# A change to a kernel

A Trainium2 kernel in raw Bass. Each change is traced through the code before it is run; then its result is given, and at the end why.

## The inputs

From the reference program:

~~~python
D_MODEL = 1024
BATCH = 1
SEQ = 256
DEPTH = 2
N_MIXERS = 2
N_CONV_LAYERS = (DEPTH + 1) // 2
N_MLA_LAYERS = DEPTH // 2
N_DENSE_LAYERS = (DEPTH + 1) // 2
N_MOE_LAYERS = DEPTH // 2
CONV_WIDTH = 3
N_HEADS = 8
QK_NOPE_DIM = 128
QK_ROPE_DIM = 64
QK_HEAD_DIM = QK_NOPE_DIM + QK_ROPE_DIM
V_HEAD_DIM = 128
Q_LORA_RANK = 384
KV_LORA_RANK = 256
ROPE_THETA = 10000.0
Q_BLOCK = 128
D_FF_DENSE = 2816
N_EXPERTS = 8
TOP_K = 2
D_FF_EXPERT = 2048
EPS = 1e-6
N_A_LAYERS = (DEPTH + N_MIXERS - 1) // N_MIXERS
N_B_LAYERS = DEPTH // N_MIXERS
ATTN_HEAD_DIM = 128
ATTN_HEADS = D_MODEL // ATTN_HEAD_DIM
MOBA_BLOCK = 256
MOBA_TOPK = 3
Q_CHUNK = 128
SSM_EXPAND = 2
SSM_D_INNER = SSM_EXPAND * D_MODEL
SSM_HEAD_DIM = 64
SSM_HEADS = SSM_D_INNER // SSM_HEAD_DIM
SSM_GROUPS = 8
SSM_HEADS_PER_GROUP = SSM_HEADS // SSM_GROUPS
SSM_STATE = 128
SSM_CONV = 4
SSM_CHUNK = 128
SSM_CONV_DIM = SSM_D_INNER + 2 * SSM_GROUPS * SSM_STATE
D_FF = 2816
_drawn_inputs = setup_inputs
def setup_inputs(seed=0):
    out = dict(first_inputs(seed))
    for name, value in second_inputs(seed + 1).items():
        if name != "x":
            out[name + "_2"] = value
    return out
def setup_inputs(seed=0):
    import zlib
    import numpy as np
    out = dict(_drawn_inputs(seed))
    spreads = {}
    factors = {'mla_q_a_norm': 8.0,
     'mla_kv_a_norm': 5.093,
     'mla_q_norm': 8.0,
     'mla_k_norm': 6.369,
     'attn_q_norm_2': 5.921,
     'attn_k_norm_2': 6.226,
     'ssm_conv_b_2': 3.164,
     'ffn2_norm_2': 5.463,
     'ssm_d_2': 2.784,
     'ssm_norm_2': 10.627}
    for name, (base, spread) in spreads.items():
        noise = np.random.default_rng([zlib.crc32(name.encode()), seed]).standard_normal(out[name].shape)
        drawn = base * np.exp(spread * noise) if base else spread * noise
        out[name] = __import__('jax').numpy.asarray(drawn.astype(out[name].dtype))
    for name, factor in factors.items():
        out[name] = (out[name] * factor).astype(out[name].dtype)
    return out
~~~

## The kernel

This version passes the check below. Parts that the changes do not touch are left out, as marked.

~~~python
import itertools
import numpy as np
import concourse.bass as bass
from concourse import mybir
from concourse.alu_op_type import AluOpType as ALU
from contextlib import ExitStack
F32 = mybir.dt.float32
F32R = mybir.dt.float32r
I32 = mybir.dt.int32
ACT = mybir.ActivationFunctionType
AX = mybir.AxisListType
P = 128
SEQ = 256
NT = SEQ // P
# ... lines 15 to 32 left out
SSM_HEADS = 32
SSM_HEAD = 64
GROUPS = 8
PER_GROUP = SSM_HEADS // GROUPS
# ... lines 37 to 42 left out
def program(nc, a, out):
    ctx = ExitStack()
    with ctx:
        def sb(name, shape, dt=F32):
            return ctx.enter_context(nc.sbuf_tensor(name, shape, dt))
        def sem(name):
            return ctx.enter_context(nc.semaphore(name))
# ... lines 50 to 61 left out
        hT_hi = sb("hT_hi", [P, 2 * SEQ], F32R)
        hT_lo = sb("hT_lo", [P, 2 * SEQ], F32R)
# ... lines 64 to 68 left out
        ident = sb("ident", [P, P])
# ... lines 70 to 75 left out
        aux = sb("aux", [P, 1408])
# ... lines 77 to 80 left out
        ident_r = sb("ident_r", [P, P], F32R)
        later_r = sb("later_r", [P, P], F32R)
# ... lines 83 to 95 left out
        gu = ctx.enter_context(nc.psum_tensor("gu", [P, 2, 512], F32))
# ... lines 97 to 141 left out
        def stage(kind, slabs=0, tp=0, hi=0, x=0, chunk=0, norm=0, **kw):
# ... lines 143 to 146 left out
        def ffn_stage(C, scale, experts=1, gates=None):
# ... lines 148 to 238 left out
        for before, f, after in zip([None] + stages[:-1], stages, stages[1:] + [None]):
# ... lines 240 to 244 left out
        for f, after in zip(stages, stages[3:]):
# ... lines 246 to 259 left out
        def small(n, at=0):
            return silu_g[:, :, :].rearrange("p t n -> p (t n)")[:, at:at + n]
# ... lines 262 to 291 left out
        ssm_x = area(0, 4096).rearrange("p (t n) -> p t n", t=NT)
        ssm_bc = area(4096, 4096).rearrange("p (b n) -> p b n", b=16)
        ssm_z = area(8192, 4096).rearrange("p (t n) -> p t n", t=NT)
        cv_x = [aux[:, 512 * n:512 * n + 512] for n in range(2)]
        si_x = [aux2[:, 0:512], area(12288, 512)]
# ... lines 297 to 303 stand in the diff
        b_tok = aux[:, 1280:1408]
        xdt_buf = [area(12288, 256), area(12544, 256)]
        xdecay, state = aux2[:, 0:256], aux2[:, 256:512]
        ssm_const, ssm_rows, dt_ready, dt_e, a_ready, a_rate, cum_full, cum_neg, cum_exp = [sem(n) for n in (
# ... lines 308 to 322 stand in the diff
        inv_freq = area(7168, 96)
        pos_int = area(7296, 4).bitcast(I32).rearrange("p (w t) -> p w t", w=2)
        pos_f = area(7312, 4).rearrange("p (w t) -> p w t", w=2)
        ang = area(7328, 3 * 192).rearrange("p (a n) -> p a n", a=3)
        MB_ORDER = [(0, 0), (1, 0), (0, 1), (1, 1), (2, 0), (2, 1)]
# ... lines 328 to 331 left out
        def mb_bank(c, t):
            return gu[:, t] if c == 0 else acc[:, 2 * ((c + 1) % 2) + t]
# ... lines 334 to 418 left out
        def _(pool):
# ... lines 420 to 437 left out
            for name in ("mla_q_norm", "mla_k_norm", "attn_q_norm_2", "attn_k_norm_2"):
                n = a[name].shape[-1]
                pool.dma_start(gains[:, at:at + n], a[name].broadcast_to([P, n])).then_inc(gains_loaded, 16)
                at += n
            pool.dma_start(inv_freq[:, :], a["inv_freq"].broadcast_to([P, 96])).then_inc(pos_loaded, 16)
# ... lines 443 to 450 left out
            for f in stages_used:
# ... lines 452 to 462 left out
                if f.kind == "ssm":
# ... lines 464 to 468 left out
                    for v, name in ((skip_bc, "ssm_d_2"), (bias_bc, "ssm_dt_bias_2"), (alog_bc, "ssm_a_log_2")):
                        pool.dma_start(v, a[name].broadcast_to([P, SSM_HEADS])).then_inc(ssm_rows, 16)
                    for g in range(GROUPS):
                        pool.wait_ge(sd_sq, 2 * (g + 1))
# ... lines 473 to 475 left out
                        pool.tensor_tensor(rstd, ss, n_half[:, 0:NT], ALU.pow).then_inc(sd_root, 1)
# ... lines 477 to 535 left out
        def _(act):
            def split_hi(base, k, i, per):
# ... lines 538 to 541 left out
                act.activation(whi[:, n0 % SPLIT, 0:w], raw[:, n0 % RAW, 0:w], ACT.Copy).then_inc(slab_hi, 1)
# ... lines 543 to 580 left out
            def ffn(f):
                C = f.C
                def t_hi(c, i, ex, to=hT):
                    act.wait_ge(tp_full, f.u0 + c + 1 + 2 * i + C * ex)
                    act.activation(to[0], tp[:, (f.u0 + c) % 2], ACT.Copy).then_inc(tp_hi, 1)
                def at(k, i, ex):
# ... lines 587 to 593 left out
                    if kind == "up_b":
                        act.wait_ge(gu_half, f.c0 + c + 1 + 2 * i + C * ex)
                        act.activation(silu_g[:, 0, :], gu[:, 0, 0:FC], ACT.Silu,
                                       scale=n_rstd[:, f.m - 1, 0:1]).then_inc(gu_silu, 1)
                        used(act, f.s0, k, i, C // 2 * ex)
                        act.activation(silu_g[:, 1, :], gu[:, 1, 0:FC], ACT.Silu,
                                       scale=n_rstd[:, f.m - 1, 1:2]).then_inc(gu_silu, 1)
# ... lines 601 to 607 left out
            def routed(f):
# ... lines 609 to 617 left out
                def odd_operand():
                    act.drain()
                    act.activation(xg_hi[1], xg_odd, ACT.Copy).then_inc(odd_hi_done, 1)
                def result(e):
                    act.activation(yg_hi, acc[:, 0:2, :], ACT.Copy).then_inc(yg_hi_done, 1)
                def last_result(n):
# ... lines 624 to 627 left out
                    act.activation(yg_hi[:, 512 * n:512 * n + 512], acc[:, n], ACT.Copy).then_inc(yg_hi_done, 1)
                def at(k, ex, first, last, pair):
# ... lines 630 to 637 left out
                    if kind == "up_b":
                        used(act, f.s0, k, 0, C // 2 * ex)
                        act.activation(silu_g[:, 0, :], gu[:, c % 2, 0:FC], ACT.Silu).then_inc(gu_silu, 2)
                    t = 0 if first and k == 2 else c + 1 if kind == "down" and k != 3 * C - 1 else None
                    if t is not None:
# ... lines 643 to 647 left out
                        act.activation(to[0][:, 0:2 * P], bank[:, 0:2 * P], ACT.Copy).then_inc(tp_hi, 1)
# ... lines 649 to 660 left out
            def mla(f):
                def positions_of(n):
                    return range(ML_AT[n], ML_AT[n] + (6 if n in (5, 6, 8, 9) else 8))
                def down_copied(c):
                    used(act, f.s0, 2 * c + 1)
                    bank, cs = ((gu, slice(Q_RANK, DOWN)), (acc, slice(0, Q_RANK)))[c]
                    for t in range(NT):
                        r = act.activation(mla_dn[:, t, cs], bank[:, t, 0:cs.stop - cs.start], ACT.Copy,
                                           scale=n_rstd[:, f.m - 1, t:t + 1])
# ... lines 670 to 687 left out
                def keys_copied(quad):
                    act.wait_ge(ml_keys, quad + 1)
                    act.wait_ge(lat_root, 1)
                    for t in range(NT):
                        r = act.activation(ml_k[quad][:, t].rearrange("p h n -> p (h n)"), ml_bank(4 * quad, t), ACT.Copy,
                                           scale=lat_rstd[:, 1, t:t + 1])
# ... lines 694 to 698 left out
                def values_copied(quad):
                    used(act, f.s0, 4 + 3 * quad)
                    for t in range(NT):
                        r = act.activation(ml_v[:, t, 512 * quad:512 * (quad + 1)], ml_bank(4 * quad + 1, t), ACT.Copy,
                                           scale=lat_rstd[:, 1, t:t + 1])
                    r.then_inc(ml_evac, 1)
                def queries_copied(pair):
# ... lines 706 to 709 left out
                    for t in range(NT):
                        r = act.activation(v[:, t], ml_bank(4 * quad + 2 + odd, t)[:, 0:384], ACT.Copy,
                                           scale=lat_rstd[:, 0, t:t + 1])
# ... lines 713 to 716 left out
                def turned_copied(pair):
# ... lines 718 to 720 left out
                    act.activation(ml_rT[pair % 2], ml_Pb, ACT.Copy).then_inc(ml_rstaged, 1)
                def staged(h):
# ... lines 723 to 726 left out
                    act.activation(ml_qkT[h % 2][:, SEQ:], ml_T[:, SEQ:], ACT.Copy).then_inc(ml_staged, 1)
                def exponents(h):
# ... lines 729 to 731 left out
                    for t in range(NT):
                        cs = slice(t * P, (2 * t + 1) * P)
                        r = act.activation(ml_p[h % 2][:, cs], ml_S[h % 2][:, cs], ACT.Exp, bias=s_neg[:, h, t:t + 1],
                                           scale=ml_stat(qk_rstd, 0, h, t), accum_out=s_sum[:, h, t:t + 1])
                    r.then_inc(ml_exp, 1)
                def probs_copied(h):
# ... lines 738 to 740 left out
                    act.activation(ml_pT[h % 3], ml_Pb[:, 0:384], ACT.Copy).then_inc(ml_probcopy, 1)
                def values_hi(h):
                    act.wait_ge(ml_values, h + 1)
                    act.activation(actB_hi[:, h, :], ml_T[:, 0:SEQ], ACT.Copy).then_inc(ml_ohi, 1)
# ... lines 745 to 794 left out
            def moba(f):
# ... lines 796 to 808 left out
                def staged(h):
# ... lines 810 to 812 left out
                    act.activation(mb_qkT[h % 2], mb_T, ACT.Copy).then_inc(mb_staged, 1)
                def exponents(h):
# ... lines 815 to 817 left out
                    for t in range(NT):
                        cs = slice(t * P, (2 * t + 1) * P)
                        r = act.activation(mb_p[:, cs], mb_S[h % 2][:, cs], ACT.Exp, bias=s_neg[:, h, t:t + 1],
                                           scale=mb_stat(qk_rstd, 0, h, t), accum_out=s_sum[:, h, t:t + 1])
                    r.then_inc(mb_exp, 1)
                def probs_copied(h):
# ... lines 824 to 826 left out
                    act.activation(mb_pT[h % 5], mb_P[:, 0:384], ACT.Copy).then_inc(mb_probcopy, 1)
                def values_hi(h):
                    act.wait_ge(mb_values, h + 1)
                    act.activation(actB_hi[:, h, :], mb_T[:, 0:SEQ], ACT.Copy).then_inc(mb_ohi, 1)
# ... lines 831 to 852 left out
            def ssm(f):
                def diagonal_hi(b):
                    v, g0 = V_MIX2, 8
                    act.wait_ge(tp_full, f.u0 + b + 1)
                    for j in range(2):
                        r = act.activation(actB_hi[:, 2 * b + j, :], tp[:, (f.u0 + b) % 2, j * SEQ:(j + 1) * SEQ],
                                           ACT.Copy, scale=col(v, g0 + 2 * b + j))
                    r.then_inc(tp_hi, 1)
                def z_silu(c):
                    used(act, f.s0, (1, 20, 22, 24)[c])
                    for t in range(NT):
                        r = act.activation(ssm_z[:, t, 512 * c:512 * (c + 1)], (gu[:, t], acc[:, 2 + t], acc[:, t], acc[:, 2 + t])[c],
                                           ACT.Silu, scale=n_rstd[:, f.m - 1, t:t + 1])
                    r.then_inc(sz_silu, 1)
                def silu_conv(p):
                    act.wait_ge(sx_conv, p + 1)
                    if 2 <= p < 8:
                        act.wait_ge(tp_full, f.u0 + 4 + p - 1)
                    for b in range(2):
# ... lines 872 to 895 stand in the diff
                def step_squares(n):
                    g, t = n // 2, n % 2
                    act.wait_ge(sd_read, n + 1)
                    act.activation(sq_junk, ssm_x[:, t, 256 * g:256 * (g + 1)], ACT.Square,
                                   accum_out=qk_ss[:, 0, 8 * t + g:8 * t + g + 1]).then_inc(sd_sq, 1)
                    act.drain()
                def group_hi(b):
# ... lines 903 to 905 left out
                    for j in range(2):
                        r = act.activation(hi_t[:, (2 * b + j) % KT, :], tp[:, 1, j * SEQ:(j + 1) * SEQ],
                                           ACT.Copy, scale=col(V_SNORM, 2 * b + j))
# ... lines 909 to 920 left out
                act.activation(decay_rate, alog_bc, ACT.Exp).then_inc(a_rate, 1)
                used(act, f.s0, 2)
                act.activation(dt_heads, dt_psum, ACT.Copy).then_inc(dt_copied, 1)
                for p in range(16):
# ... lines 925 to 928 left out
                    for b in range(2):
                        r = act.activation(cv_x[p % 2][:, b * SEQ:(b + 1) * SEQ], banks6[p % 3][:, b * SEQ:(b + 1) * SEQ],
                                           ACT.Copy, scale=col(V_SCONV, 32 * (TAPS - 1) + 2 * p + b))
                    r.then_inc(sx_copy, 1)
                    if p:
                        silu_conv(p - 1)
                    if p == 1:
                        act.wait_ge(dt_ready, 1)
# ... lines 937 to 943 stand in the diff
                            silu_conv(15)
                            act.wait_ge(cum_neg, 2)
                            act.activation(decay0, decay0, ACT.Exp)
                            act.activation(exp_cum1, exp_cum1, ACT.Exp).then_inc(cum_exp, 1)
                        if g in (168, 184, 200):
# ... lines 949 to 955 stand in the diff
                            if g == SD_S[s] + 4:
                                step_squares(s)
                        for b in range(GROUPS):
                            if g == SD_Y[b] + 1:
# ... lines 960 to 964 left out
            def tables():
                act.wait_ge(masks_ready, 2)
                act.activation(ident_r[:, :], ident[:, :], ACT.Copy)
                act.activation(later_r[:, :], aux2[:, 0:P], ACT.Copy)
                act.wait_ge(router_loaded, 16)
                act.activation(router_hi[:, :], router_w[:, :], ACT.Copy).then_inc(router_split, 1)
# ... lines 971 to 981 left out
            for f in stages_used[1:]:
# ... lines 983 to 986 left out
                elif f.kind == "router":
# ... lines 988 to 990 left out
                    act.activation(logits_T, acc[0:EXPERTS, 0, 0:SEQ], ACT.Copy).then_inc(router_copied, 1)
                    act.wait_ge(norm_rstd, f.m)
                    act.activation(rows_hi[:, 0, :], x[:, 0, :], ACT.Copy, scale=n_rstd[:, f.m - 1, 0:1]).then_inc(rows_hi_done, 1)
                    act.wait_ge(router_shift, 1)
                    act.activation(rt[1], rt[0], ACT.Exp).then_inc(router_exp, 1)
                    act.activation(rows_hi[:, 1, :], x[:, 1, :], ACT.Copy, scale=n_rstd[:, f.m - 1, 1:2]).then_inc(rows_hi_done, 1)
# ... lines 997 to 1002 left out
                elif f.kind == "conv_in":
                    for n in range(12):
                        ahead(f.s0, n)
                        g = n // 3
                        if n % 3 == 0:
                            used(act, f.s0, n)
                            act.activation(cT, banks6[n % 3], ACT.Copy).then_inc(conv_c, 1)
                        if n % 3 == 2:
                            act.wait_ge(conv_g, g + 1)
                            act.activation(actB_hi[:, 2 * g:2 * g + 2, :].rearrange("p b n -> p (b n)"), gT,
                                           ACT.Copy).then_inc(conv_hi, 1)
# ... lines 1014 to 1022 left out
        def _(dve):
            dve.memset(zero_r[:, :].bitcast(F32), 0.0).then_inc(zero_ready, 1)
            def split_lo(base, k, i, per):
# ... lines 1026 to 1028 left out
                dve.tensor_tensor(wlo[:, n0 % SPLIT, 0:w], raw[:, n0 % RAW, 0:w], whi[:, n0 % SPLIT, 0:w].bitcast(F32),
                                  ALU.subtract).then_inc(slab_split, 1)
# ... lines 1031 to 1080 left out
            def ffn(f):
                C = f.C
                def t_lo(c, i, ex, to=hT):
                    dve.wait_ge(tp_hi, f.h0 + c + 1 + 2 * i + C * ex)
                    dve.tensor_tensor(to[1], tp[:, (f.u0 + c) % 2], to[0].bitcast(F32),
                                      ALU.subtract).then_inc(tp_read, 1)
# ... lines 1087 to 1120 left out
            def mla(f):
# ... lines 1122 to 1154 left out
                def keys_scaled(quad):
# ... lines 1156 to 1158 left out
                    dve.tensor_tensor(ml_key_rope[quad], ml_key.unsqueeze(2).broadcast_to([P, NT, 4, QK_ROPE]),
                                      rstd.broadcast_to([P, NT, 4, QK_ROPE]), ALU.mult).then_inc(ml_ready, 1)
                def queries_summed(pair):
                    quad, odd = pair // 2, pair % 2
                    dve.wait_ge(ml_squared, 3 * quad + 2 + odd)
                    dve.tensor_reduce(qk_ss[:, 0, 4 * pair:4 * pair + 4],
                                      ml_square[:, 0:768].rearrange("p (g n) -> p g n", n=QK_NOPE + QK_ROPE), AX.X,
                                      ALU.add).then_inc(ml_summed, 1)
# ... lines 1167 to 1189 left out
                def values_lo(h):
                    dve.wait_ge(ml_ohi, h + 1)
                    dve.tensor_tensor(actB_lo[:, h, :], ml_T[:, 0:SEQ], actB_hi[:, h, :].bitcast(F32),
                                      ALU.subtract).then_inc(ml_olo, 1)
# ... lines 1194 to 1238 left out
            def moba(f):
# ... lines 1240 to 1243 left out
                def summed(w, quad):
                    dve.wait_ge(mb_squared, 2 * quad + w + 1)
                    dve.tensor_reduce(qk_ss[:, w, 8 * quad:8 * quad + 8], mb_square.rearrange("p (g n) -> p g n", n=HEAD), AX.X,
                                      ALU.add).then_inc(mb_summed, 1)
# ... lines 1248 to 1263 left out
                def keys_scaled(quad):
# ... lines 1265 to 1267 left out
                    dve.tensor_tensor(v, v, qk_rstd[:, 1, 8 * quad:8 * quad + 8].rearrange(
                        "p (t h) -> p t h", t=NT).unsqueeze(3).broadcast_to([P, NT, 4, HEAD]), ALU.mult).then_inc(mb_ready, 1)
# ... lines 1270 to 1288 left out
                def values_lo(h):
                    dve.wait_ge(mb_ohi, h + 1)
                    dve.tensor_tensor(actB_lo[:, h, :], mb_T[:, 0:SEQ], actB_hi[:, h, :].bitcast(F32),
                                      ALU.subtract).then_inc(mb_olo, 1)
# ... lines 1293 to 1349 left out
            def routed(f):
# ... lines 1351 to 1359 left out
                def odd_operand(q):
                    dve.wait_ge(odd_hi_done, q + 1)
                    dve.tensor_tensor(xg_lo[1], xg_odd, xg_hi[1].bitcast(F32), ALU.subtract).then_inc(odd_lo_done, 1)
                def result_lo(e):
                    dve.wait_ge(yg_hi_done, e + 1)
                    dve.tensor_tensor(yg_lo, acc[:, 0:2, :].rearrange("p b n -> p (b n)"), yg_hi.bitcast(F32),
                                      ALU.subtract).then_inc(yg_lo_done, 1)
                def last_result_lo(n):
                    cs = slice(512 * n, 512 * n + 512)
                    dve.wait_ge(yg_hi_done, EXPERTS + n)
                    dve.tensor_tensor(yg_lo[:, cs], acc[:, n], yg_hi[:, cs].bitcast(F32), ALU.subtract).then_inc(yg_lo_done, 1)
                def add(e, t):
                    dve.wait_ge(scattered, 2 * e + 1 + t)
                    dve.scalar_tensor_tensor(x[:, t], acc[:, 2:4, :].rearrange("p b n -> p (b n)"), gates[:, t, bass.ds(e, 1)],
                                             x[:, t], ALU.mult, ALU.add).then_inc(x_ready, 1)
                def at(k, ex, first, last, pair):
# ... lines 1376 to 1384 left out
                    if kind == "up_b":
                        dve.wait_ge(gu_silu, 2 * (f.c0 + c + 1) + 2 * C * ex)
                        dve.tensor_tensor(h_tok[:, 0, :], gu[:, c % 2, FC:2 * FC], silu_g[:, 0, :], ALU.mult).then_inc(gu_read, 2)
# ... lines 1388 to 1390 left out
                    if t is not None:
                        dve.wait_ge(tp_hi, f.h0 + t + 1 + C * ex)
                        hi, lo = hT_spare if last and t == C - 1 else hT
                        dve.tensor_tensor(lo[:, 0:2 * P], tp[:, (f.u0 + t) % 2, 0:2 * P], hi[:, 0:2 * P].bitcast(F32),
                                          ALU.subtract).then_inc(tp_read, 1)
# ... lines 1396 to 1415 left out
            def router(f):
# ... lines 1417 to 1419 left out
                def rows_low(t):
                    dve.wait_ge(rows_hi_done, t + 1)
                    dve.scalar_tensor_tensor(rows_lo[:, t, :], x[:, t, :], n_rstd[:, f.m - 1, t:t + 1],
                                             rows_hi[:, t, :].bitcast(F32), ALU.mult, ALU.subtract).then_inc(rows_lo_done, 1)
# ... lines 1424 to 1434 left out
                dve.tensor_tensor(shifted, logits, row(mx), ALU.subtract).then_inc(router_shift, 1)
# ... lines 1436 to 1458 left out
                dve.tensor_tensor(sel.rearrange("p (t e) -> p t e", t=NT), one1, one2, ALU.add).then_inc(route_sel, 1)
# ... lines 1460 to 1478 left out
            def step_sizes_biased():
# ... lines 1480 to 1486 left out
                dve.tensor_tensor(dt_abs, dt_abs, dt_in, ALU.max).then_inc(dt_ready, 1)
# ... lines 1488 to 1498 left out
            def step_sizes_series(powers):
                for k in powers:
                    dve.drain()
                    dve.tensor_tensor(dt_poly, dt_poly, dt_z2, ALU.mult)
                    dve.drain()
                    dve.tensor_scalar(dt_poly, dt_poly, 2.0 / k, None, ALU.add)
            def step_sizes_done():
                dve.drain()
                dve.tensor_tensor(dt_poly, dt_poly, dt_z, ALU.mult)
                dve.tensor_scalar(dt_in, dt_in, 0.0, None, ALU.max)
                dve.drain()
                dve.tensor_tensor(dt_tok, dt_in, dt_poly, ALU.add)
                dve.wait_ge(a_rate, 1)
                dve.tensor_scalar(decay_rate, decay_rate, -1.0, None, ALU.mult)
# ... lines 1513 to 1524 stand in the diff
                    return v.unsqueeze(2).broadcast_to([P, PER_GROUP, SSM_HEAD])
                def diagonal_lo(b):
                    v, g0 = V_MIX2, 8
                    dve.wait_ge(tp_hi, f.h0 + b + 1)
                    for j in range(2):
                        r = dve.scalar_tensor_tensor(actB_lo[:, 2 * b + j, :], tp[:, (f.u0 + b) % 2, j * SEQ:(j + 1) * SEQ],
                                                     col(v, g0 + 2 * b + j),
                                                     actB_hi[:, 2 * b + j, :].bitcast(F32), ALU.mult, ALU.subtract)
# ... lines 1533 to 1537 left out
                def step_x(n):
                    g, t = n // 2, n % 2
                    hs = slice(PER_GROUP * g, PER_GROUP * (g + 1))
                    ts = slice(SSM_HEADS * t + PER_GROUP * g, SSM_HEADS * t + PER_GROUP * (g + 1))
                    xs = ssm_x[:, t, 256 * g:256 * (g + 1)].rearrange(heads, h=PER_GROUP)
                    if n == 0:
                        dve.wait_ge(cum_exp, 1)
                    if n >= 2:
                        dve.wait_ge(sd_y, n - 1)
                    r = dve.tensor_tensor(xdt_buf[n % 2].rearrange(heads, h=PER_GROUP), xs, per_head(dt_tok[:, ts]), ALU.mult)
                    if t == 0:
                        dve.drain()
                        r = dve.tensor_tensor(xdecay.rearrange(heads, h=PER_GROUP), xdt_buf[n % 2].rearrange(heads, h=PER_GROUP),
# ... lines 1551 to 1559 stand in the diff
                    g, t = n // 2, n % 2
                    hs = slice(PER_GROUP * g, PER_GROUP * (g + 1))
                    xs = ssm_x[:, t, 256 * g:256 * (g + 1)]
                    dve.wait_ge(sd_y, n + 1)
                    dve.drain()
                    r = dve.tensor_tensor(xs, xs, tp[:, 0, 0:256], ALU.add)
                    if t:
                        r = dve.tensor_tensor(y_off.rearrange(heads, h=PER_GROUP),
                                              tp[:, 0, 256:512].rearrange(heads, h=PER_GROUP), per_head(exp_cum1[:, hs]), ALU.mult)
                    r.then_inc(sd_free, 1)
# ... lines 1570 to 1574 left out
                    dve.tensor_tensor(xs, xs, ssm_z[:, t, 256 * g:256 * (g + 1)], ALU.mult).then_inc(sd_read, 1)
                def group_scaled(b):
                    dve.wait_ge(sd_root, b + 1)
# ... lines 1578 to 1580 left out
                    r.then_inc(sd_tok, 1)
# ... lines 1582 to 1597 left out
                r.then_inc(ssm_diag, 1)
# ... lines 1599 to 1602 left out
                for p in range(16):
# ... lines 1604 to 1620 left out
                    elif p == 3:
                        step_sizes_series((15, 13, 11, 9))
                    elif p == 4:
                        step_sizes_series((7, 5, 3, 1))
                    elif p == 5:
# ... lines 1626 to 1644 stand in the diff
                                step_combined(s)
                        for b in range(GROUPS):
                            if g == SD_Y[b] - 1:
                                group_scaled(b)
                            if g == SD_Y[b] + 2:
# ... lines 1650 to 1658 left out
            def tables():
# ... lines 1660 to 1684 left out
                dve.tensor_scalar(a1, a1, float(np.pi / 2), None, ALU.add).then_inc(angles, 1)
# ... lines 1686 to 1695 left out
            for f in stages_used[1:]:
# ... lines 1697 to 1708 left out
                elif f.kind == "conv_in":
                    for n in range(12):
# ... lines 1711 to 1727 left out
                        if n % 3 == 2:
# ... lines 1729 to 1734 left out
                            dve.tensor_tensor(actB_lo[:, 2 * g:2 * g + 2, :].rearrange("p b n -> p (b n)"), gT,
                                              actB_hi[:, 2 * g:2 * g + 2, :].rearrange("p b n -> p (b n)").bitcast(F32),
                                              ALU.subtract).then_inc(conv_lo, 1)
# ... lines 1738 to 1750 left out
        def _(pe):
# ... lines 1752 to 1796 left out
            def rows_slab(f, n, aT_hi, aT_lo, kts, width, banks, start, stop, first=False, between=None):
                sl = (f.s0 + n) % SPLIT
                w = [z[:, sl, 0:len(kts) * width].rearrange("p (k n) -> p k n", n=width) for z in (whi, wlo)]
                for j, kt in enumerate(kts):
# ... lines 1801 to 1804 left out
                    for t in range(NT):
                        ts = slice(t * P, (t + 1) * P)
# ... lines 1807 to 1838 left out
            def ffn(f):
# ... lines 1840 to 1848 left out
                def at(k, i, ex):
# ... lines 1850 to 1878 left out
                    def up(t, kt):
                        ts = slice(t * P, (t + 1) * P)
# ... lines 1881 to 1911 left out
            def mla(f):
# ... lines 1913 to 1992 left out
                def down(n):
# ... lines 1994 to 1997 left out
                    for j in range(4):
# ... lines 1999 to 2003 left out
                        for t in range(NT):
                            ts = slice(t * P, (t + 1) * P)
# ... lines 2006 to 2011 left out
                def keys_values(n):
                    quad, sl = n // 7, (f.s0 + n) % SPLIT
                    w = [z[:, sl].rearrange("p (k n) -> p k n", k=2) for z in (whi, wlo)]
                    for part in range(2):
# ... lines 2016 to 2019 left out
                        for j in range(2):
                            for t in range(NT):
                                ts, cs = slice(t * P, (t + 1) * P), slice(512 * part, 512 * (part + 1))
# ... lines 2023 to 2031 left out
                def queries(n):
# ... lines 2033 to 2035 left out
                    for kt in range(3):
                        for t in range(NT):
                            ts = slice(t * P, (t + 1) * P)
# ... lines 2039 to 2043 left out
                def out_part(n, half):
# ... lines 2045 to 2047 left out
                    for j in range(2):
                        kt = 2 * (n - 10) + j
                        for t in range(NT):
                            ts = slice(t * P, (t + 1) * P)
# ... lines 2052 to 2075 left out
            def moba(f):
# ... lines 2077 to 2126 left out
                def projected(n):
# ... lines 2128 to 2133 left out
                    for j in range(4):
# ... lines 2135 to 2139 left out
                        for t in range(NT):
                            ts = slice(t * P, (t + 1) * P)
# ... lines 2142 to 2146 left out
                def out_part(n, half, beats=False):
# ... lines 2148 to 2150 left out
                    for j in range(2):
                        kt = 2 * (n - 12) + j
                        for t in range(NT):
                            ts = slice(t * P, (t + 1) * P)
# ... lines 2155 to 2228 left out
            def routed(f):
                C = f.C
                def rows_back(odd, o, t, cs):
                    ts = slice(t * P, (t + 1) * P)
# ... lines 2233 to 2313 left out
            def ssm(f):
                def diagonal_T(b):
                    u = f.u0 + b
                    pe.wait_ge(tp_read, u - 1)
                    pe.wait_ge(ssm_diag, 1)
# ... lines 2319 to 2323 left out
                def x_tokens(p):
# ... lines 2325 to 2327 left out
                    for t in range(NT):
                        for b in range(2):
                            r = pe.transpose(tp[:, u % 2, (2 * t + b) * P:(2 * t + b + 1) * P],
                                             si_x[p % 2][:, b * SEQ + t * P:b * SEQ + (t + 1) * P], ident[:, :])
                    r.then_inc(tp_full, 1)
                def first(n):
                    g, t = n // 2, n % 2
# ... lines 2335 to 2358 stand in the diff
                    pe.wait_ge(sd_m, n + 1)
                    if n:
                        pe.wait_ge(sd_free, n)
                    else:
                        pe.wait_ge(tp_read, f.u0 + 12)
                    for r in range(PER_GROUP):
                        hs = slice(r * SSM_HEAD, (r + 1) * SSM_HEAD)
# ... lines 2366 to 2372 stand in the diff
                        i = pe.matmul(tp[:, 0, 256:512], ssm_bc[:, 8 + g, P:2 * P], state, start=True, stop=True)
                    i.then_inc(sd_y, 1)
                def group_T(b):
                    pe.wait_ge(sd_tok, b + 1)
                    pe.wait_ge(tp_read, f.u0 + 12 + b)
                    for j in range(2):
                        for t in range(NT):
                            r = pe.transpose(tp[:, 1, (2 * j + t) * P:(2 * j + t + 1) * P],
                                             ssm_x[:, t, (2 * b + j) * P:(2 * b + j + 1) * P], ident[:, :])
# ... lines 2382 to 2391 left out
                def rows(n, act, kts, banks, start, stop, step):
                    sl = (f.s0 + n) % SPLIT
                    w = [z[:, sl].rearrange("p (k n) -> p k n", n=512) for z in (whi, wlo)]
                    for j, kt in enumerate(kts):
# ... lines 2396 to 2399 left out
                        for t in range(NT):
                            ts = slice(t * P, (t + 1) * P)
# ... lines 2402 to 2425 left out
                for p in range(16):
# ... lines 2427 to 2430 left out
                    if p == 0:
                        pe.wait_ge(dt_copied, 1)
                        for t in range(NT):
                            r = pe.transpose(dt_turned[:, t * SSM_HEADS:(t + 1) * SSM_HEADS], dt_heads[:, t * P:(t + 1) * P],
                                             ident[0:SSM_HEADS, 0:SSM_HEADS])
# ... lines 2436 to 2438 left out
                    if p == 7:
                        pe.wait_ge(a_ready, 1)
                        pe.wait_ge(ssm_const, 1)
                        pe.wait_ge(sz_silu, 1)
                        for t in range(NT):
# ... lines 2444 to 2451 stand in the diff
                    c = (n - 17) // 2
                    if n % 2:
                        pe.wait_ge(*((sx_conv, 15), (sx_conv, 16), (sz_silu, 2))[c - 1])
                    rows(n, A, halves[(n - 19) % 2], [acc[:, 2 * (c % 2) + t] for t in range(NT)], n % 2 == 1, n % 2 == 0, ssd_steps)
                for n in range(25, 33):
# ... lines 2457 to 2599 left out
~~~

## The check

Each version is built for the chip and then run in the instruction-level simulator with its race detector on. The run must end, and the outputs must be finite and agree with the reference within bounds. A version can fail by a data race, a semaphore race, a deadlock, NaN or inf, wrong values, a read of memory that it has not written, or a refusal by the build. The simulator fills memory that was never written with NaN and refuses most reads of bytes that still belong to an earlier tile.

## Change 1, to the kernel above

~~~diff
--- before.py
+++ after.py
@@ -297,7 +297,7 @@
         tri, ones = small2(128, 0), small2(128, 128)
         skip_bc, bias_bc, alog_bc, decay_rate = [small2(32, 256 + 32 * n) for n in range(4)]
         dt_tok, a_tok = small2(64, 384), small2(64, 448)
-        dt_in, dt_abs, dt_exp, dt_z, dt_z2, dt_poly, neg_cum = [small(64, 64 * n) for n in range(7)]
+        dt_in, dt_abs, dt_exp, dt_z, dt_z2, dt_poly, cum_col = [small(64, 64 * n) for n in range(7)]
         decay0, exp_cum1 = small(32, 448), small(32, 480)
         m_buf = [aux[:, 0:512], aux[:, 512:1024]]
         cb_buf = [aux[:, 1024:1152], aux[:, 1152:1280]]
@@ -308,15 +308,17 @@
             "ssm_const", "ssm_rows", "dt_ready", "dt_e", "a_ready", "a_rate", "cum_full", "cum_neg", "cum_exp")]
         dt_copied, dt_tokens = sem("dt_copied"), sem("dt_tokens")
         sx_copy, sx_conv, sx_silu, sz_silu = sem("sx_copy"), sem("sx_conv"), sem("sx_silu"), sem("sz_silu")
-        sd_cb, sd_seg, sd_cbe, sd_exp, sd_x, sd_m, sd_y, sd_st, sd_read, sd_sq, sd_root, sd_tok = [sem(n) for n in (
-            "sd_cb", "sd_seg", "sd_cbe", "sd_exp", "sd_x", "sd_m", "sd_y", "sd_st", "sd_read", "sd_sq", "sd_root", "sd_tok")]
+        sd_cb, sd_cbe, sd_exp, sd_x, sd_m, sd_y, sd_st, sd_read, sd_sq, sd_root, sd_tok = [sem(n) for n in (
+            "sd_cb", "sd_cbe", "sd_exp", "sd_x", "sd_m", "sd_y", "sd_st", "sd_read", "sd_sq", "sd_root", "sd_tok")]
         sq_junk, y_off = small(256, 0), sb("y_off", [P, 256])[:, :]
         dt_heads = y_off[0:SSM_HEADS]
         dt_psum, dt_turned = acc[0:SSM_HEADS, 3, 0:SEQ], acc[:, 3, SEQ:SEQ + 2 * SSM_HEADS]
-        a_twice = aux[:, 1024:1152].rearrange("p (t c h) -> p t c h", t=NT, c=2)
-        cum_T, cum_rows = gu[0:2 * SSM_HEADS, 0, 0:SEQ], hT_hi[0:2 * SSM_HEADS, 0:SEQ]
-        head_of = hT_hi[0:2 * SSM_HEADS, SEQ:SEQ + SSM_HEADS]
-        ssm_diag, cum_hi, cum_ready, sd_free = [sem(n) for n in ("ssm_diag", "cum_hi", "cum_ready", "sd_free")]
+        cum_T = gu[0:SSM_HEADS, 0, 0:SEQ]
+        cum_rows = nc.dram_tensor("cum_rows", [NT, SSM_HEADS, P], F32, kind="Internal").ap()
+        row_buf = [v[:, :].bitcast(F32) for v in (hT_hi, hT_lo)]
+        row_full = [sem("row_full%d" % n) for n in range(2)]
+        ssm_diag, cum_copied, cum_stored, sd_gap, sd_bt, sd_free = [sem(n) for n in (
+            "ssm_diag", "cum_copied", "cum_stored", "sd_gap", "sd_bt", "sd_free")]
         SD_F = [153] + [161 + 32 * n // 7 for n in range(15)]
         SD_S = [163] + [g + 7 for g in SD_F[1:]]
         SD_Y = [SD_S[2 * n + 1] + 10 for n in range(GROUPS)]
@@ -872,24 +874,31 @@
                         o = si_x[p % 2][:, b * SEQ:(b + 1) * SEQ] if p < 8 else ssm_bc[:, 2 * (p - 8) + b, :]
                         r = act.activation(o, cv_x[p % 2][:, b * SEQ:(b + 1) * SEQ], ACT.Silu, bias=col(V_SBIAS, 2 * p + b))
                     r.then_inc(sx_silu, 1)
+                def rows_from(n):
+                    act.dma_start(row_buf[n % 2], cum_rows[n % 2, PER_GROUP * (n // 2):PER_GROUP * (n // 2 + 1)].rearrange(
+                        "(o h) n -> o (h n)", o=1).broadcast_to([P, PER_GROUP * P])).then_inc(row_full[n % 2], 16)
                 def step_copied(n):
                     act.wait_ge(sd_cb, n + 1)
                     if n >= 2:
-                        act.wait_ge(sd_m, n - 1)
                         act.wait_ge(sd_y, n - 1)
-                    if n % 2 == 0:
-                        act.activation(b_tok, gu[:, 0, P:2 * P], ACT.Copy)
-                    act.activation(cb_buf[n % 2], gu[:, 0, 0:P], ACT.Copy).then_inc(sd_cbe, 1)
+                    act.activation(b_tok, gu[:, 0, 0:P], ACT.Copy).then_inc(sd_bt, 1)
                 def step_exp(n):
                     g, t = n // 2, n % 2
-                    act.wait_ge(sd_seg, n + 1)
+                    act.wait_ge(row_full[t], 16 * (g + 1))
                     if n == 0:
                         act.wait_ge(sx_silu, 16)
+                    if n >= 2:
+                        act.wait_ge(sd_y, n - 1)
                     for r in range(PER_GROUP):
                         h = PER_GROUP * g + r
-                        i = act.activation(m_buf[n % 2][:, r * P:(r + 1) * P], gu[:, 1, r * P:(r + 1) * P], ACT.Exp,
-                                           bias=neg_cum[:, SSM_HEADS * t + h:SSM_HEADS * t + h + 1])
-                    i.then_inc(sd_exp, 1)
+                        rs = slice(r * P, (r + 1) * P)
+                        i = act.activation(m_buf[t][:, rs], row_buf[t][:, rs], ACT.Relu, scale=-1.0,
+                                           bias=cum_col[:, SSM_HEADS * t + h:SSM_HEADS * t + h + 1])
+                    i.then_inc(sd_gap, 1)
+                    act.wait_ge(sd_gap, n + 1)
+                    act.activation(m_buf[t], m_buf[t], ACT.Exp, scale=-1.0).then_inc(sd_exp, 1)
+                    if n < 14:
+                        rows_from(n + 2)
                 def step_state(n):
                     act.wait_ge(sd_y, n + 1)
                     act.activation(state, gu[:, 0, 256:512], ACT.Copy).then_inc(sd_st, 1)
@@ -937,7 +946,14 @@
                         act.activation(dt_exp, dt_abs, ACT.Exp, scale=-1.0).then_inc(dt_e, 1)
                     if p == 8:
                         act.wait_ge(cum_full, 1)
-                        act.activation(cum_rows, cum_T, ACT.Copy).then_inc(cum_hi, 1)
+                        act.activation(dt_heads, cum_T, ACT.Copy).then_inc(cum_copied, 1)
+                        act.wait_ge(cum_copied, 1)
+                        act.dma_start(cum_rows.rearrange("t h n -> h t n"), dt_heads.rearrange("h (t n) -> h t n", t=NT)
+                                      ).then_inc(cum_stored, 16)
+                    if p == 11:
+                        act.wait_ge(cum_stored, 16)
+                        for n in range(2):
+                            rows_from(n)
                 for n in range(19, 33):
                     for g in range(8 * n, 8 * n + 8):
                         if g == 152:
@@ -949,7 +965,8 @@
                             z_silu((g - 152) // 16)
                         for s in range(16):
                             if g == SD_F[s] + 1:
-                                step_copied(s)
+                                if s % 2 == 0:
+                                    step_copied(s)
                                 step_exp(s)
                             if s % 2 == 0 and g == SD_S[s] + 1:
                                 step_state(s)
@@ -1513,12 +1530,7 @@
                 dve.drain()
                 a = a_tok.rearrange("p (t h) -> p t h", t=NT)
                 dve.tensor_tensor(a, dt_tok.rearrange("p (t h) -> p t h", t=NT),
-                                  decay_rate.unsqueeze(1).broadcast_to([P, NT, SSM_HEADS]), ALU.mult)
-                for c in range(2):
-                    dve.tensor_copy(head_of[SSM_HEADS * c:SSM_HEADS * (c + 1)],
-                                    ident[SSM_HEADS * c:SSM_HEADS * (c + 1), SSM_HEADS * c:SSM_HEADS * (c + 1)])
-                dve.drain()
-                dve.tensor_copy(a_twice, a.unsqueeze(2).broadcast_to([P, NT, 2, SSM_HEADS])).then_inc(a_ready, 1)
+                                  decay_rate.unsqueeze(1).broadcast_to([P, NT, SSM_HEADS]), ALU.mult).then_inc(a_ready, 1)
             def ssm(f):
                 heads = "p (h n) -> p h n"
                 def per_head(v):
@@ -1551,9 +1563,12 @@
                                               per_head(decay0[:, hs]), ALU.mult)
                     r.then_inc(sd_x, 1)
                     dve.tensor_tensor(xs, xs, per_head(skip_bc[:, hs]), ALU.mult)
+                def step_cb(n):
+                    dve.wait_ge(sd_cb, n + 1)
+                    dve.tensor_tensor(cb_buf[n % 2], gu[:, 1, 0:P], tri, ALU.mult).then_inc(sd_cbe, 1)
                 def step_m(n):
-                    dve.wait_ge(sd_cbe, n + 1)
                     dve.wait_ge(sd_exp, n + 1)
+                    dve.drain()
                     m = m_buf[n % 2].rearrange(heads, h=PER_GROUP)
                     dve.tensor_tensor(m, m, cb_buf[n % 2].unsqueeze(1).broadcast_to([P, PER_GROUP, P]), ALU.mult).then_inc(sd_m, 1)
                 def step_combined(n):
@@ -1626,19 +1641,16 @@
                         step_sizes_done()
                     elif p == 9:
                         dve.wait_ge(cum_full, 1)
-                        dve.tensor_scalar(neg_cum, gu[:, 1, 0:64], -1.0, None, ALU.mult)
+                        dve.tensor_copy(cum_col, gu[:, 1, 0:64])
                         dve.tensor_copy(exp_cum1, gu[:, 1, 32:64])
                         dve.drain()
-                        dve.tensor_tensor(decay0, gu[:, 1, 64:96], neg_cum[:, 0:32], ALU.add).then_inc(cum_neg, 2)
-                        dve.wait_ge(cum_hi, 1)
-                        lows = cum_rows[SSM_HEADS:2 * SSM_HEADS]
-                        dve.tensor_tensor(lows, cum_T[SSM_HEADS:2 * SSM_HEADS], lows.bitcast(F32), ALU.subtract
-                                          ).then_inc(cum_ready, 1)
+                        dve.tensor_tensor(decay0, gu[:, 1, 64:96], cum_col[:, 0:32], ALU.subtract).then_inc(cum_neg, 2)
                 for n in range(19, 33):
                     for g in range(8 * n, 8 * n + 8):
                         for s in range(16):
                             if g == SD_F[s]:
                                 step_x(s)
+                                step_cb(s)
                             if g == SD_F[s] + 4:
                                 step_m(s)
                             if g == SD_S[s] + 2:
@@ -2335,24 +2347,16 @@
                     ts = slice(t * P, (t + 1) * P)
                     pe.wait_ge(sx_silu, 13 + g // 2)
                     if n == 0:
-                        pe.wait_ge(cum_ready, 1)
                         pe.wait_ge(cum_neg, 2)
+                        pe.wait_ge(cum_copied, 1)
                     else:
                         pe.wait_ge(sd_cbe, n)
-                        pe.wait_ge(sd_exp, n)
                         if t == 0:
                             pe.wait_ge(sd_st, g)
-                    r = pe.matmul(gu[:, 0, 0:P], ssm_bc[:, g, ts], ssm_bc[:, 8 + g, ts], start=True, stop=True)
+                    r = pe.matmul(gu[:, 1, 0:P], ssm_bc[:, g, ts], ssm_bc[:, 8 + g, ts], start=True, stop=True)
                     if t == 0:
-                        r = pe.transpose(gu[:, 0, P:2 * P], ssm_bc[:, g, ts], ident[:, :])
+                        r = pe.transpose(gu[:, 0, 0:P], ssm_bc[:, g, ts], ident[:, :])
                     r.then_inc(sd_cb, 1)
-                    pe.matmul(gu[:, 1].rearrange("p (a n) -> p a n", a=PER_GROUP), ident_r[:, :],
-                              later_r[:, :].unsqueeze(1).broadcast_to([P, PER_GROUP, P]), start=True, stop=False)
-                    for r in range(PER_GROUP):
-                        h = PER_GROUP * g + r
-                        i = pe.matmul(gu[:, 1, r * P:(r + 1) * P], head_of[:, h:h + 1].broadcast_to([2 * SSM_HEADS, P]),
-                                      cum_rows[:, ts], start=False, stop=r == PER_GROUP - 1)
-                    i.then_inc(sd_seg, 1)
                 def second(n):
                     g, t = n // 2, n % 2
                     pe.wait_ge(sd_x, n + 1)
@@ -2366,7 +2370,7 @@
                         i = pe.matmul(tp[:, 0, hs], m_buf[n % 2][:, r * P:(r + 1) * P], xdt_buf[n % 2][:, hs],
                                       start=True, stop=True)
                     if t == 0:
-                        pe.wait_ge(sd_cbe, n + 2)
+                        pe.wait_ge(sd_bt, g + 1)
                         i = pe.matmul(gu[:, 0, 256:512], b_tok, xdecay, start=True, stop=True)
                     else:
                         pe.wait_ge(sd_st, g + 1)
@@ -2444,8 +2448,7 @@
                             pe.matmul(gu[:, 1, 32 * t:32 * (t + 1)], tri, a_tok[:, 32 * t:32 * (t + 1)], start=True, stop=True)
                         pe.matmul(gu[:, 1, 64:96], ones, a_tok[:, 0:32], start=True, stop=True)
                         for t in range(NT):
-                            r = pe.matmul(cum_T[:, t * P:(t + 1) * P], a_twice[:, t].rearrange("p c h -> p (c h)"), tri,
-                                          start=True, stop=True)
+                            r = pe.matmul(cum_T[:, t * P:(t + 1) * P], a_tok[:, 32 * t:32 * (t + 1)], tri, start=True, stop=True)
                         r.then_inc(cum_full, 1)
                 for n in range(19, 25):
                     wait_slab(f.s0, n)
~~~

### Trace

1. Hunks in order.
- `neg_cum` is renamed `cum_col`; same bytes, `small(64, 384)`.
- Semaphores: `sd_seg`, `cum_hi`, `cum_ready` go; `row_full[0..1]`, `cum_copied`, `cum_stored`, `sd_gap`, `sd_bt` come. `cum_T` shrinks to 32 partitions of `gu[:,0]`. `cum_rows` becomes DRAM [2,32,128]. `row_buf` = `hT_hi`, `hT_lo` as F32, [128,512].
- ACT: `rows_from` broadcasts 4 head rows by DMA; `step_copied` copies only `b_tok`; `step_exp` becomes Relu then Exp into `m_buf`.
- ACT p==8: `cum_T` to `dt_heads` to DRAM; p==11: `rows_from(0)`, `rows_from(1)`.
- `step_copied` runs only for even s.
- DVE: `a_twice`, `head_of` removed; `a_ready` moves to the multiply.
- DVE: new `step_cb` (reads `gu[:,1,0:P]`, `tri`; writes `cb_buf`; increments `sd_cbe`); `step_m` drops `sd_cbe`, gains a drain.
- DVE p==9: copy and subtract; the `lows` block goes.
- PE `first`: CB to bank `gu[:,1]`, transpose to `gu[:,0,0:P]`; `sd_exp` wait and segment matmuls removed.
- PE `second`: `sd_bt` replaces `sd_cbe`.
- PE p==7: `cum_T` from `a_tok` directly.

2. Values. `cum_T[h, i]` = Σ_k a[k,h]·tri[k,i] and `cum_col[p,h]` = Σ_k tri[k,p]·a[k,h], so `tri[k,i]` is 1 for k ≤ i. Old m[j,i] = exp(cum_i − cum_j + later). New: Relu(cum_j − cum_i), then exp of its negative. With a ≤ 0, for i ≥ j this is exp(cum_i − cum_j); for i < j it is 1, zeroed by `tri[j,i]` in `cb_buf`. The exponent never exceeds 0, so no inf. `decay0` = total − cum, as before. Shapes: lhsT [128,32], rhs [128,128], output [32,128].

3. The cum path. Do ACT and DVE meet in a bank after `cum_full`? ACT reads `gu[0:32,0]`, DVE reads `gu[:,1]`: different banks. Is `dt_heads` still read by the p==0 transposes? PE matmuls complete in order, so `cum_full` at p==7 follows them. The store waits `cum_copied ≥ 1`; the loads wait `cum_stored ≥ 16`. Later `y_off` overwrites `dt_heads`: `step_combined(1)` waits `sd_y ≥ 2`, which needs `sd_m`, `sd_exp`, `row_full`, and so `cum_stored`. That chain orders it.

4. `rows_from` slots. n=0: `cum_rows[0,0:4]` to `hT_hi`, `row_full[0]` → 16. n=7: `cum_rows[1,12:16]`, `row_full[1]` → 64, and `step_exp(7)` waits 16·4. n=15: heads 28:32, wait 128. One DMA is in flight per semaphore. Does `rows_from(n+2)` overwrite `row_buf[t]` under the Relu reads? `act.wait_ge(sd_gap, n + 1)` stands before it, and `sd_gap` rides on the last Relu. The DMA could also land on earlier FFN reads of `hT`; those matmuls precede `cum_full` on PE, which ACT waited for. Plain F32 to F32 copy, no cast, so HWDGE from ACT is legal; a repeating source is allowed. The next writers of `hT` after this stage are left out.

5. `m_buf`. The removed `sd_m` wait: `step_exp(n)` now waits `sd_y ≥ n−1`, meaning `second(n−2)` finished, which itself waited `sd_m ≥ n−1`. Exp after Relu in place is held by `sd_gap`. `cum_col` is read after `act.wait_ge(cum_neg, 2)` at g==152, before `step_exp(0)` at 154; the bytes and waits of `neg_cum` carry over, and `sq_junk` is `small(256, 0)`, below 384.

6. `cb_buf` and bank `gu[:,1]`. `first(n)` waits `sd_cbe ≥ n`, so `step_cb(n−1)` has read the bank before it is rewritten; `first(0)` waits `cum_neg ≥ 2` for the p==9 reads. `step_cb(n)` overwrites `cb_buf[n%2]`, read by `step_m(n−2)`; `step_x(n)` just before it waits `sd_y ≥ n−1`, which implies `sd_m ≥ n−1`. `step_m(n)` reads it after `dve.drain()`. Order on DVE: SD_F = 153, 161, 165, 170, 174, 179, 183, …; `step_m(1)` at 165 and `step_x(2)` at 165 run in s order, different slots. One PSUM input per instruction. `z_silu(0)` reads `gu[:,1]` earlier, covered by `sz_silu` at p==7.

7. Bank `gu[:,0]`, PE against ACT. `first(0)` waits `cum_copied` before transposing over `cum_T`. Even n=2g: wait `sd_st ≥ g`, so `step_state(2g−2)` has read 256:512, and ACT's earlier `step_copied(2g−2)` precedes it in strict FIFO; also `second(2g−2)` waited `sd_bt ≥ g`. Odd `first` no longer touches bank 0, which is why dropping `sd_exp` costs nothing there. `second(2g)` writes 256:512 after `sd_bt ≥ g+1`, when ACT's read of 0:128 is complete. `step_state(2g)` waits `sd_y ≥ 2g+1`. Could ACT's `step_copied(2g+2)` overlap a PE write in bank 0? It waits `sd_cb ≥ 2g+3`; the next bank-0 write is `second(2g+2)`, behind `sd_bt ≥ g+2`. No overlap.

8. `b_tok`. `step_copied(n)` waits `sd_y ≥ n−1`; the last reader is `second(n−2)`, which makes `sd_y` = n−1. Counts: `sd_bt` reaches 8 at n=14, where g+1 = 8.

9. Deadlock? DVE now blocks at SD_F[s] on `sd_cb ≥ s+1`. SD_S = 163, 168, 172, 177, 181, 186. PE order by position: first0 (153), first1 (161), second0 (163), first2 (165), second1 (168), first3 (170), second2 (172), first4 (174); the PE placement lines are left out, but the passing wait `sd_cbe ≥ n+2` in `second(0)` needed first1 ahead of second0.
- first1 needs `step_cb(0)` at DVE 153: needs first0, `cum_exp` (ACT 152). Met.
- second0 needs `step_m(0)` at DVE 157, `step_exp(0)` at ACT 154, `sd_bt ≥ 1` at 154.
- first2 needs `step_cb(1)` (DVE 161) and `step_state(0)` (ACT 164, after second0). ACT 162 `step_exp(1)` needs only `row_full[1]`.
- DVE 165: `step_combined(0)` (s=0, after second0), `step_m(1)`, `step_x(2)` (`sd_y ≥ 1`), `step_cb(2)` (first2). All upstream.
- second1 needs `sd_free ≥ 1`, `sd_m ≥ 2`: both at DVE 165 ahead of `step_cb(2)`.
- DVE 170: `step_combined(1)`, `step_x(3)` (`sd_y ≥ 2`, second1 at 168), `step_cb(3)` (first3, needing `step_cb(2)`).
- Middle: first4 needs `step_state(2)` at ACT 173; ACT 171 `step_exp(3)` needs second1. ACT 175 `step_copied(4)` needs second2.
- Last: SD_F[15] = 161+64 = 225; first15 needs `step_cb(14)` at 220; `step_exp(15)` needs `sd_y ≥ 14`, second13 at SD_S[13] = 222.
Each new wait points at an earlier or equal position, with no cycle. DVE duties of earlier positions (`split_lo` for slabs PE needs) precede `step_cb` in the same way they preceded `step_x`, whose `sd_y` wait already tied DVE to PE progress.

10. `a_ready` now sits on the multiply that writes `a_tok`, PE's only new operand at p==7. `step_cb` follows `step_x`'s write to `xs`, unrelated bytes. Space: 32 KiB DRAM, four more semaphores.

11. Forecast. No certain fault was found. Possible ones, in order: a race on `hT_hi`/`hT_lo` with unseen later writers, a builder objection to the ACT-issued broadcast DMA into F32R tensors, a schedule cycle in unseen PE lines. The riskiest new access is `rows_from(n + 2)` rewriting `row_buf[t]`, closed by `act.wait_ge(sd_gap, n + 1)`. The version should pass.

Verdict before the run: it passes the check (chance of passing: 72 in 100).

### Result

The version passed the check. It also gave the right result on a Trainium2 chip.

## Why change 1 passed

A near version failed with a data race:

~~~text
PsumBankConflict: PSUM bank conflict (core 0): DVE READ(gu) and the earlier Activation READ(gu) both use PSUM bank 5, partitions 0-31, and nothing orders them: the earlier instruction is Activation instruction #1072 and engine DVE is only synchronized with Activation instructions through #1071.
Prior Instruction I-3320 : ACT Activation wait:S[sd_cb]>=1 out=[dt.float32@aux_set+1280:[[1408, 128], [1, 128]]] in=[dt.float32@gu_set+640:[[1024, 128], [1, 128]], 0, 1, 0] func=ActivationFunctionType.Copy  update:S[sd_bt]++1
[cut]
~~~

From that version to this one:

~~~diff
--- before.py
+++ after.py
@@ -882,5 +882,5 @@
                     if n >= 2:
                         act.wait_ge(sd_y, n - 1)
-                    act.activation(b_tok, gu[:, 1, P:2 * P], ACT.Copy).then_inc(sd_bt, 1)
+                    act.activation(b_tok, gu[:, 0, 0:P], ACT.Copy).then_inc(sd_bt, 1)
                 def step_exp(n):
                     g, t = n // 2, n % 2
@@ -2352,8 +2352,9 @@
                     else:
                         pe.wait_ge(sd_cbe, n)
-                        pe.wait_ge(sd_bt, (n + 1) // 2)
+                        if t == 0:
+                            pe.wait_ge(sd_st, g)
                     r = pe.matmul(gu[:, 1, 0:P], ssm_bc[:, g, ts], ssm_bc[:, 8 + g, ts], start=True, stop=True)
                     if t == 0:
-                        r = pe.transpose(gu[:, 1, P:2 * P], ssm_bc[:, g, ts], ident[:, :])
+                        r = pe.transpose(gu[:, 0, 0:P], ssm_bc[:, g, ts], ident[:, :])
                     r.then_inc(sd_cb, 1)
                 def second(n):
@@ -2371,6 +2372,4 @@
                     if t == 0:
                         pe.wait_ge(sd_bt, g + 1)
-                        if g:
-                            pe.wait_ge(sd_st, g)
                         i = pe.matmul(gu[:, 0, 256:512], b_tok, xdecay, start=True, stop=True)
                     else:
~~~

The weakest place is the PSUM tensor `gu`, which now has two readers released by one semaphore. `step_cb` on DVE and `step_copied` on ACT both wait `sd_cb ≥ n + 1`, and neither waits for the other.

In the near version the transpose went to `gu[:, 1, P:2 * P]`, beside the product in `gu[:, 1, 0:P]`. The message shows the ACT Copy I-3320 with `wait:S[sd_cb]>=1`, reading `gu_set+640` (512 + 128, that is `gu[:, 1, P:2 * P]`) into `aux_set+1280` (`b_tok`), against a DVE read in bank 5. The DVE instruction is cut from the message; it is likely `step_cb(0)`.

The rule is in the message and in the Trainium skill, "PSUM — Partial Sum Buffer": two engines on one bank and quadrant at once collide, reads against reads and disjoint columns included.

The passing version separates them: `pe.transpose(gu[:, 0, 0:P], ...)` and `act.activation(b_tok, gu[:, 0, 0:P], ACT.Copy)` use one bank, and DVE reads `gu[:, 1, 0:P]` in the other. The transpose now shares a bank with the state matmul, so `pe.wait_ge(sd_st, g)` stands in `first` and holds it until `step_state` has read `gu[:, 0, 256:512]`. The kernel before the change had ACT alone reading both results, in one bank.

The trace in hindsight. The forecast was right. Steps 6 and 7 decided it: one follows the users of `gu[:, 1]`, the other those of `gu[:, 0]` with the `sd_st` and `sd_bt` waits. Neither asked directly whether ACT and DVE meet after `sd_cb`, and step 11 named `rows_from(n + 2)` as the riskiest access instead.

Step 10 is false in "four more semaphores": `sd_seg`, `cum_hi` and `cum_ready` go, six come, a net of three. Step 7 gives only the `gu[:, 0]` part of the reason for dropping the `sd_exp` wait: that wait held the segment matmuls off the old Exp reads of `gu[:, 1]`, which are gone because `step_exp` now reads `row_buf` and no PSUM.

Step 9 rested on left-out PE placement lines, step 2 inferred `tri`, and step 4 left later writers of `hT` open. The pass settles the build, deadlock and `hT` doubts for the check; the chip run gave the right result.

To carry over. When a change moves one reader of a PSUM result to another engine and both readers wait on the same semaphore, check that they read different banks or quadrants, or that one waits for the other; different columns of one bank are not enough. After moving an output to another bank, check that its writer waits for that bank's last reader.
